# A change to a kernel

A Trainium2 kernel in Tile. Each change is traced through the code before it is run; then its result is given, and at the end why.

## The inputs

From the reference program:

~~~python
D_MODEL = 1024
BATCH = 1
SEQ = 1024
DEPTH = 2
CTX_LEN = 256
GRID_W = 64
Q_BLOCK = 128
ROPE_THETA = 10000.0
NORM_EPS = 1e-6
N_MIXERS = 2
GQA_HEADS = 16
GQA_KV_HEADS = 4
GQA_GROUP = GQA_HEADS // GQA_KV_HEADS
GQA_HEAD_DIM = 64
GQA_WIDTH = GQA_HEADS * GQA_HEAD_DIM
GQA_KV_WIDTH = GQA_KV_HEADS * GQA_HEAD_DIM
GQA_IN_COLS = 2 * GQA_KV_WIDTH + 2 * GQA_WIDTH
GQA_CTX_COLS = 2 * GQA_KV_WIDTH
MLA_HEADS = 16
MLA_NOPE = 64
MLA_ROPE = 32
MLA_V = 64
MLA_Q_LORA = 384
MLA_KV_LORA = 256
MLA_WIDTH = MLA_HEADS * MLA_V
MLA_CTX_COLS = MLA_KV_LORA + MLA_ROPE
MLA_IN_COLS = MLA_CTX_COLS + MLA_Q_LORA + MLA_WIDTH
kernel_name = "hybrid_gqa_mla_diffusion_block"
_drawn_inputs = setup_inputs
def setup_inputs(seed: int = 0) -> dict:
    key = jax.random.key(seed)
    ks = jax.random.split(key, 24)
    D = D_MODEL
    return {
        "x": _normal(ks[0], (BATCH, SEQ, D), 1.0),
        "c": _normal(ks[1], (BATCH, D), 1.0),
        "ctx": _normal(ks[2], (BATCH, CTX_LEN, D), 1.0),
        "c_ctx": _normal(ks[3], (D,), 1.0),
        "l0_w_mod": _normal(ks[4], (D, 3 * D), 0.5 * D ** -0.5),
        "l0_b_mod": _normal(ks[5], (3 * D,), 0.01),
        "l0_norm": _gain(ks[6], D),
        "l0_w_in": _normal(ks[7], (D, GQA_IN_COLS), D ** -0.5),
        "l0_q_norm": _gain(ks[8], GQA_HEAD_DIM),
        "l0_k_norm": _gain(ks[9], GQA_HEAD_DIM),
        "l0_w_out": _normal(ks[10], (GQA_WIDTH, D), GQA_WIDTH ** -0.5),
        "l1_w_mod": _normal(ks[11], (D, 3 * D), 0.5 * D ** -0.5),
        "l1_b_mod": _normal(ks[12], (3 * D,), 0.01),
        "l1_norm": _gain(ks[13], D),
        "l1_w_in": _normal(ks[14], (D, MLA_IN_COLS), D ** -0.5),
        "l1_kv_a_norm": _gain(ks[15], MLA_KV_LORA),
        "l1_w_kv_b": _normal(ks[16], (MLA_KV_LORA, MLA_HEADS * (MLA_NOPE + MLA_V)), MLA_KV_LORA ** -0.5),
        "l1_q_a_norm": _gain(ks[17], MLA_Q_LORA),
        "l1_w_q_b": _normal(ks[18], (MLA_Q_LORA, MLA_HEADS * (MLA_NOPE + MLA_ROPE)), MLA_Q_LORA ** -0.5),
        "l1_q_norm": _gain(ks[19], MLA_NOPE + MLA_ROPE),
        "l1_k_nope_norm": _gain(ks[20], MLA_NOPE),
        "l1_k_rope_norm": _gain(ks[21], MLA_ROPE),
        "l1_w_out": _normal(ks[22], (MLA_WIDTH, D), MLA_WIDTH ** -0.5),
    }
def setup_inputs(seed=0):
    import zlib
    import numpy as np
    out = dict(_drawn_inputs(seed))
    spreads = {}
    factors = {'ctx': 8.0,
     'c_ctx': 3.369,
     'l0_b_mod': 8.0,
     'l0_norm': 8.0,
     'l0_q_norm': 8.0,
     'l0_k_norm': 8.0,
     'l1_b_mod': 8.0,
     'l1_norm': 8.0,
     'l1_kv_a_norm': 8.0,
     'l1_q_a_norm': 8.0,
     'l1_w_q_b': 4.025,
     'l1_q_norm': 8.0,
     'l1_k_nope_norm': 8.0,
     'l1_k_rope_norm': 21.726}
    for name, (base, spread) in spreads.items():
        noise = np.random.default_rng([zlib.crc32(name.encode()), seed]).standard_normal(out[name].shape)
        drawn = base * np.exp(spread * noise) if base else spread * noise
        out[name] = __import__('jax').numpy.asarray(drawn.astype(out[name].dtype))
    for name, factor in factors.items():
        out[name] = (out[name] * factor).astype(out[name].dtype)
    return out
~~~

## The kernel

This version passes the check below. Parts that the changes do not touch are left out, as marked.

~~~python
from contextlib import ExitStack
import numpy as np
import concourse.bass as bass
import concourse.tile as tile
from concourse import mybir
from concourse.masks import make_identity
from concourse._compat import with_exitstack
F32 = mybir.dt.float32
F32R = mybir.dt.float32r
BF16 = mybir.dt.bfloat16
AF = mybir.ActivationFunctionType
ALU = mybir.AluOpType
AX = mybir.AxisListType
PSUM = bass.MemoryType.PSUM
DRAM = bass.MemoryType.DRAM
P = 128
D = 1024
KT = D // P
NL = 1024
NC = 256
NT = NL + NC
TL = NL // P
TT = NT // P
# ... lines 24 to 27 left out
def hybrid_kernel(ctx: ExitStack, tc: tile.TileContext, ins: dict, out: bass.AP):
# ... lines 29 to 35 left out
    rawp = ctx.enter_context(tc.tile_pool(name="raw", bufs=3))
# ... lines 37 to 46 left out
    x1d = dram.tile([NT, D], F32, name="x1d")
    gated = [dram.tile([2, D], F32, name=f"gated{i}") for i in range(2)]
# ... lines 49 to 59 left out
    vd = [dram.tile([n, TT, P, 256], F32, name=f"vd{n}") for n in (1, 4)]
    sgd = [dram.tile([8, P, NT], F32, name="sgd0"), dram.tile([8, P, NL], F32, name="sgd1")]
    od = [dram.tile([8, P, NT], F32, name="od0"), dram.tile([8, P, NL], F32, name="od1")]
    def in_order(engine):
        return tc.manual_schedule(engines={engine})
# ... lines 65 to 67 left out
    def mm3(ps, lh, ll, rh, rl, ks, first=True, last=True, between=None):
        ks = list(ks)
        for i, k in enumerate(ks):
            pe.matmul(ps, lhsT=lh(k), rhs=rh(k), start=first and i == 0, stop=False)
# ... lines 72 to 75 left out
    def staged(items, *stages):
        items = list(items)
        held = {}
        for t in range(len(items) + len(stages) - 1):
            for j, stage in enumerate(stages):
# ... lines 81 to 85 left out
    def rstd_of(small, ss, n, tag):
        w = ss.shape[-1]
        ms = small.tile([P, w], F32, name=tag + "_ms", tag=tag + "_ms")
        dve.tensor_scalar(ms, ss, 1.0 / n, EPS, op0=ALU.mult, op1=ALU.add)
# ... lines 90 to 101 left out
    def load_weight(w, kt, c0, cols, share=2, slot=None, todo=None):
# ... lines 103 to 108 left out
        for k in range(0, kt, step):
            for c in range(0, cols, wid):
                n = min(step, kt - k)
                def piece(k=k, n=n, c=c):
                    r = rawp.tile([P, 1024], F32, name="wraw", tag="wraw")
                    rv = r[:, : n * wid].rearrange("p (k n) -> p k n", n=wid)
                    ks, cs = slice(k, k + n), slice(c, c + wid)
# ... lines 116 to 128 left out
    A = [const.tile([P, KT, 2], F32, name=f"A{i}") for i in range(2)]
    Bv = [const.tile([P, KT, 2], F32, name=f"B{i}") for i in range(2)]
    class ModPart:
# ... lines 132 to 135 left out
        def load(self, k, m=1):
            c0 = self.sec * D + self.part * self.n
# ... lines 138 to 150 left out
        def end(self):
            l, sec, st, n = self.l, self.sec, self.st, self.n
            cs = slice(self.part * n, self.part * n + n)
            if sec == 2:
                brow = self.rowp.tile([P, 512], F32, name="modbrow", tag="w512")[:2, :n]
                for r in range(2):
                    sp.dma_start(brow[r:r + 1, :],
                                 ins[f"l{l}_b_mod"][2 * D + cs.start:2 * D + cs.stop].rearrange("(o n) -> o n", o=1))
                pg = self.ps_tp.tile([P, 512], F32, name="tp", tag="tp")[:2, :n]
                pe.matmul(pg, lhsT=fold, rhs=st["row"], start=True, stop=True)
                dve.tensor_add(brow, pg, brow)
                sp.dma_start(gated[l][:, cs], brow)
                return
            t = self.ps_tp.tile([P, 512], F32, name="tp", tag="tp")
            nk = n // P
            for k in range(nk):
                pe.matmul(t[:, 2 * k:2 * k + 2], lhsT=st["row"][:, k * P:(k + 1) * P], rhs=fold, start=True, stop=True)
            tv = t[:, :2 * nk].rearrange("p (k j) -> p k j", j=2)
            k0 = nk * self.part
            ks = slice(k0, k0 + nk)
            bias = colsT[:, l, 8 * sec + k0:8 * sec + k0 + nk].unsqueeze(2).broadcast_to([P, nk, 2])
            if sec == 0:
                dve.tensor_tensor(Bv[l][:, ks, :], tv, bias, op=ALU.add)
            else:
                nw = colsT[:, l, 24 + k0:24 + k0 + nk].unsqueeze(2).broadcast_to([P, nk, 2])
                s1 = const.tile([P, 4, 2], F32, name="mods1", tag="mods1")[:, :nk, :]
                dve.tensor_tensor(s1, tv, bias, op=ALU.add)
                dve.scalar_tensor_tensor(A[l][:, ks, :], s1, 1.0, nw, op0=ALU.add, op1=ALU.mult)
    class Plan:
# ... lines 180 to 183 left out
        def run(self):
            engines = mybir.EngineType
            with tc.manual_schedule(engines={engines.PE, engines.Activation, engines.DVE, engines.Pool, engines.SP}):
                for _, _, fn, args in sorted(self.todo, key=lambda e: e[:2]):
                    fn(*args)
    def norm_rows(xt, small):
        junk = small.tile([P, D], BF16, name="junk", tag="junk", bufs=1)
        ss = small.tile([P, 1], F32, name="xss", tag="xss")
        act.activation(junk, xt, AF.Square, accum_out=ss)
        rs = rstd_of(small, ss, D, "x")
        dve.tensor_scalar(xt, xt, rs, None, op0=ALU.mult)
    def modulate(l, pair, xs, hT, ps_tp, tmpp, share=2, k2s=range(KT // 2)):
        cond = 1 if pair == 4 else 0
        hh, hl = hT[cond]
        cs = slice(0, 256) if cond else slice(pair * 256, pair * 256 + 256)
        for k2 in k2s:
# ... lines 200 to 205 left out
            for kk in range(2):
                k = 2 * k2 + kk
                dve.tensor_scalar(h[:, kk * 256:(kk + 1) * 256], t[:, kk * 256:(kk + 1) * 256],
                                  A[l][:, k, cond:cond + 1], Bv[l][:, k, cond:cond + 1], op0=ALU.mult, op1=ALU.add)
# ... lines 210 to 213 left out
    def h_cols(hT, tt):
        hh, hl = hT[0 if tt < TL else 1]
        cs = slice((tt % TL) * P, (tt % TL + 1) * P)
        return (lambda k: hh[:, k, cs]), (lambda k: hl[:, k, cs])
    def alloc_hT(st, name, n):
# ... lines 219 to 221 left out
        return tiles.tile([P, KT, n], F32R, name="hh"), tiles.tile([P, KT, n], F32R, name="hl")
    def gate_slice(l, c, m, s0, n, w, hT, ps_mm, wk):
        hh, hl = hT[0 if s0 < NL else 1]
        hs = slice(s0 % NL, s0 % NL + n)
        ms = slice(m * P, (m + 1) * P)
        ps = ps_mm.tile([P, 512], F32, name="mm", tag="mm")
        mm3(ps[:, :n], lambda k: w[0][:, k, ms], lambda k: w[1][:, k, ms],
            lambda k: hh[:, k, hs], lambda k: hl[:, k, hs], range(KT))
        th = wk.tile([P, 512], F32, name="gth", tag="w512")
        act.activation(th[:, :n], ps[:, :n], AF.Tanh, scale=0.5)
        dve.scalar_tensor_tensor(th[:, :n], th[:, :n], 1.0, ps[:, :n], op0=ALU.add, op1=ALU.mult)
        sp.dma_start(sgd[l][4 * c + m, :, s0:s0 + n], th[:, :n])
    class Attention:
# ... lines 235 to 265 left out
        def load_v(self, u):
            key, w = u["vg"], self.ops["vw"]
            if key not in self.vcache:
                v = self.vp.tile([P, TT, w], F32, name="v", tag="v")
# ... lines 270 to 321 left out
        def do_scores(self, u, kt, p, between):
# ... lines 323 to 325 left out
            for j, (lh, rf) in enumerate(prods):
# ... lines 327 to 332 left out
        def pair_sum(self, p2):
            t = self.ap.tile([P, 1024], F32, name="acd", tag="acd", bufs=2)
            for n in range(2):
                ns = slice(n * 512, n * 512 + 512)
# ... lines 337 to 371 left out
        def finish(self, u):
# ... lines 373 to 377 left out
            def parts(dst):
                if lat:
                    r = slice(64 * u["par"], 64 * u["par"] + 64)
                    return [(slice(64 * n, 64 * n + 64), dst[u["pair"], r, 512 * n:512 * n + 512], lambda t: t)
                            for n in range(2)]
                g = u["g"]
                return [(slice(0, P), dst[2 * g:2 * g + 2, :, NL:].rearrange("a p n -> p a n"),
# ... lines 385 to 388 left out
            def total():
                t = s["av"]
                for i, part in enumerate(s["total"]):
# ... lines 392 to 398 left out
                self.later((4, spread), (6, scale), (9, store))
            def spread():
                nonlocal rb, sg
                rb = op.tile([P, 512], F32, name="rb", tag="rb", bufs=1)
                sg = op.tile([P, 512], F32, name="sg", tag="sg", bufs=1)
                for rows, src, view in parts(sgd[l]):
                    sp.dma_start(view(sg[rows, :]), src)
                for n in range(2):
                    sp.dma_start(rb[64 * n:64 * n + 64, :], rrow[n:n + 1, :].broadcast_to([64, 512]))
            def scale():
                pool.tensor_mul(rb, rb, sg)
                pool.tensor_mul(o, o, rb)
            def store():
                for rows, dst, view in parts(od[l]):
                    sp.dma_start(dst, view(o[rows, :]))
            self.totals.append(total)
        def run_turns(self):
            while self.turns:
                self.turns.pop(0)()
        def run(self, lead, ahead, extra, tail):
            count = lead
            parts = None
            with tc.manual_schedule(engines={mybir.EngineType.PE, mybir.EngineType.DVE, mybir.EngineType.Activation}):
                for t, u in enumerate(self.units):
                    kts = u["kts"]
                    for v in self.units[t:t + 2]:
                        self.load_v(v)
                    while self.started < min(t + 1 + ahead, len(self.units)):
                        self.start_unit()
                    whole = len(kts) > 4
                    cut = 6 if u is self.last_lat else 0
                    def one_more():
                        nonlocal count
                        count += 1
                        self.maxima(count, t + 1 + ahead)
                    for group in (kts[:cut], kts[cut:]):
                        if not group:
                            continue
                        end = group[-1] == kts[-1]
                        final = t == len(self.units) - 1 and end
                        p2s = [self.pp.tile([P, 2, 1024], F32, name="p", tag="p", bufs=5) for _ in range(len(group) // 2)]
                        ps = [p2[:, a, :] for p2 in p2s for a in range(2)]
                        late = not whole and t >= len(self.units) - 2
                        n1 = len(ps) - (4 if whole and end else 2 if late else 0)
                        for i, kt in enumerate(group):
                            self.run_deferred(self.step)
                            self.do_scores(u, kt, ps[i], one_more)
                            self.step += 1
                            if i < n1:
                                self.add_up(u, [ps[i]], [])
                        if final:
                            tail()
                        self.run_turns()
                        if late or final:
                            self.add_up(u, [], ps[n1:])
                        elif n1 < len(ps):
                            sums = [self.pair_sum(p2) for p2 in p2s[n1 // 2:]]
                            self.add_up(u, *(([], sums) if cut else (sums, [])))
                        if final:
                            self.run_deferred(self.step + 2)
                        while self.totals:
                            self.totals.pop(0)()
                        if t % 2 and end:
                            if parts:
                                parts()
                            parts = extra.pop(0)() if extra else None
                        self.do_av(u, group, ps)
                        self.step += (2 + len(group)) // 3
                while self.totals:
                    self.totals.pop(0)()
            self.run_deferred(self.step)
        def flush(self):
            self.run_deferred(1 << 30)
    def fetch_o(l, tt, r, ks):
        cs = slice(tt * P, (tt + 1) * P)
        sp.dma_start(r.rearrange("p (k n) -> p k n", n=P)[:, ks, :], od[l][ks, :, cs].rearrange("k p n -> p k n"))
    def fetch_first(l, n):
        rs = [rawp.tile([P, D], F32, name="oraw", tag="wraw") for _ in range(n)]
        for tt, r in enumerate(rs):
            fetch_o(l, tt, r, slice(0, KT - 1))
# ... lines 479 to 491 stand in the diff
                gb[cond] = gp.tile([P, D], F32, name="gb", tag="gb")
                sp.dma_start(gb[cond], gated[l][cond:cond + 1, :].broadcast_to([P, D]))
            sp.dma_start(t[2], resid(tt))
        def split_o(t, r, ks):
            oh, ol = t[:2]
            rv = r.rearrange("p (k n) -> p k n", n=P)[:, ks, :]
            act.copy(oh[:, ks, :], rv)
            dve.tensor_sub(ol[:, ks, :], rv, raw(oh[:, ks, :]))
        def mult(t, ks, first, last, halves=(0, 1)):
            oh, ol, xt, ys = t
            for n in halves:
                wh, wl = ws[n]
                mm3(ys[n], lambda k: oh[:, k, :], lambda k: ol[:, k, :],
                    lambda k: wh[:, k, :], lambda k: wl[:, k, :], ks, first, last)
        def add(tt, t):
            oh, ol, xt, ys = t
            cond = 0 if tt < TL else 1
            for n in range(2):
                ns = slice(n * 512, (n + 1) * 512)
                yt = op.tile([P, 512], F32, name="yt", tag="yt", bufs=2)
                dve.tensor_mul(yt, ys[n], gb[cond][:, ns])
                (dve if n else pool).tensor_add(xt[:, ns], xt[:, ns], yt)
                if tt == nt - 1 and by_half:
                    sink(tt, xt, ns)
# ... lines 516 to 547 stand in the diff
    w_in0 = ins["l0_w_in"]
    st0 = ExitStack()
    stP = ExitStack()
    ps_mm = stP.enter_context(tc.tile_pool(name="psmm0", bufs=4, space=PSUM, reuse_waits="tile"))
    stT = ExitStack()
    ps_tp = stT.enter_context(tc.tile_pool(name="pstp0", bufs=3, space=PSUM, reuse_waits="tile"))
    ps_mod = stT.enter_context(tc.tile_pool(name="psmod0", bufs=1, space=PSUM, reuse_waits="tile"))
    right = dict(side="right", reuse_waits="tile")
    lat = st0.enter_context(tc.tile_pool(name="hlat0", bufs=1, reuse_waits="tile"))
    pad(lat, 96)
    hT = [(lat.tile([P, KT, NL], F32R, name="hh"), lat.tile([P, KT, NL], F32R, name="hl")), None]
    s32 = stT.enter_context(tc.tile_pool(name="conds", bufs=1, **right)).tile([P, KT, 32], F32, name="s32")
    pool.memset(s32, 0.0)
    stR, stM, stX = ExitStack(), ExitStack(), ExitStack()
    small = stR.enter_context(tc.tile_pool(name="sml0", bufs=3, **right))
    wk = stR.enter_context(tc.tile_pool(name="wk0", bufs=6, **right))
    tab = stR.enter_context(tc.tile_pool(name="tab0", bufs=1, **right))
    sg2 = []
    xp = stX.enter_context(tc.tile_pool(name="xp0", bufs=4, **right))
    mp = [stM.enter_context(tc.tile_pool(name="modw", bufs=1, reuse_waits="tile"))]
    plan = Plan()
    def cond_load():
        rows = wk.tile([P, 512], F32, name="condrows", tag="w512")[:16, :P]
        act.dma_start(rows[0:8, :], ins["c"][0].rearrange("(a p) -> a p", p=P))
        act.dma_start(rows[8:16, :], ins["c_ctx"].rearrange("(a p) -> a p", p=P))
        return rows
    def cols_load():
        rows = wk.tile([P, 512], F32, name="colrows", tag="w512")[:64, :P]
        for l in range(2):
            act.dma_start(rows[32 * l:32 * l + 24, :], ins[f"l{l}_b_mod"].rearrange("(a p) -> a p", p=P))
            act.dma_start(rows[32 * l + 24:32 * l + 32, :], ins[f"l{l}_norm"].rearrange("(a p) -> a p", p=P))
        return rows
    def cond_setup(rows):
        dve.reduce_sum(fold, ident.rearrange("p (j i) -> p i j", j=4)[:, 0:2, :], axis=AX.X)
        t = ps_tp.tile([P, 512], F32, name="tp", tag="tp")[:, :16]
        pe.transpose(t, rows, ident[:16, :16])
        th = const.tile([P, 16], F32, name="condth")
        act.activation(th, t, AF.Tanh, scale=0.5)
        u = const.tile([P, 16], F32, name="condu")
        dve.scalar_tensor_tensor(u, th, 1.0, t, op0=ALU.add, op1=ALU.mult)
        dve.tensor_scalar(s32[:, :, 0:2], u.rearrange("p (j k) -> p k j", k=KT), 0.5, None, op0=ALU.mult)
    def cols_setup(rows):
        t = ps_tp.tile([P, 512], F32, name="tp", tag="tp")[:, :64]
        pe.transpose(t, rows, ident[:64, :64])
        dve.tensor_copy(colsT, t.rearrange("p (l j) -> p l j", l=2))
    xs = {}
    def x_load(tt):
        if tt in (4, 5):
            xs[tt] = mp[0].tile([P, 4, 256], F32, name="mraw", tag="mraw", bufs=4).rearrange("p k n -> p (k n)")
        else:
            xs[tt] = xp.tile([P, D], F32, name="xt", tag="xt")
        sp.dma_start(xs[tt], x_in[tt * P:(tt + 1) * P, :] if tt < TL else ctx_in[(tt - TL) * P:(tt - TL + 1) * P, :])
    def x_norm(tt, t, steps=(0, 1.0, 1.7)):
        st = {}
        def squares():
            junk = small.tile([P, D], BF16, name="junk", tag="junk", bufs=1)
            st["ss"] = small.tile([P, 1], F32, name="xss", tag="xss")
            act.activation(junk, xs[tt], AF.Square, accum_out=st["ss"])
        def root():
            st["rs"] = rstd_of(small, st["ss"], D, "x")
        def scale():
            dve.tensor_scalar(xs[tt], xs[tt], st["rs"], None, op0=ALU.mult)
        for d, fn in zip(steps, (squares, root, scale)):
            plan.at(t + d, fn)
    def mod_group(pair, g, t, ts, on_act, low, d=0.45):
        cond = 1 if pair == 4 else 0
        cs = slice(0, 256) if cond else slice(pair * 256, pair * 256 + 256)
        st = {}
        def turn():
            st["t"] = ps_tp.tile([P, 512], F32, name="tp", tag="tp")
            for kk in range(2):
                for j in range(2):
                    k = 2 * g + kk
                    pe.transpose(st["t"][:, kk * 256 + j * P: kk * 256 + (j + 1) * P],
                                 xs[2 * pair + j][:, k * P:(k + 1) * P], ident)
        def scale():
            st["h"] = wk.tile([P, 512], F32, name="hmod", tag="w512")
            for kk in range(2):
                k = 2 * g + kk
                dst, src = (v[:, kk * 256:(kk + 1) * 256] for v in (st["h"], st["t"]))
# ... lines 628 to 630 left out
                else:
                    dve.tensor_scalar(dst, src, a, b, op0=ALU.mult, op1=ALU.add)
# ... lines 633 to 643 left out
    def tab_alloc():
        for nm in ("k", "q"):
            t = tab.tile([P, 2, TL, 64], F32, name=f"rope_{nm}")
# ... lines 647 to 649 left out
    def tab_load():
        sp.dma_start(tabs["q"][3], ins["rope0"].rearrange("p (a t d) -> p a t d", a=2, t=TL))
    def tab_cos(nm):
        cw, _, w, _ = tabs[nm]
        pool.tensor_mul(cw, tabs["q"][0], w.unsqueeze(1).broadcast_to([P, TL, 64]))
    def tab_sin(nm):
        _, sw, w, _ = tabs[nm]
        for h in range(2):
            for s_ in range(2):
                o_ = h * 32 + s_ * 16
                i_ = h * 32 + (1 - s_) * 16
                pool.tensor_mul(sw[:, :, o_:o_ + 16], tabs["q"][1][:, :, o_:o_ + 16],
                                w[:, i_:i_ + 16].unsqueeze(1).broadcast_to([P, TL, 16]))
    ws = {}
    def weight(nm, c0, begin, loads, splits, shares=(2, 2, 2, 2)):
        pieces, held = [], []
        def alloc():
            ws[nm] = load_weight(w_in0, KT, c0, 512, 2, todo=pieces)
# ... lines 668 to 672 left out
    def products(nm, tt, i):
        if i == 0:
            acc[nm, tt] = ps_mm.tile([P, 512], F32, name="mm", tag="mm")
# ... lines 676 to 678 left out
    def finish_tile(nm, tt, e, nh, tabset, dst_h, dst_l, pair0, late=0):
# ... lines 680 to 690 left out
        def gains():
# ... lines 692 to 699 left out
            if tt < TL:
# ... lines 701 to 714 left out
        cs = slice(tt * P, (tt + 1) * P)
# ... lines 716 to 741 left out
    def gate_tile(c, m, s0, slot):
        n = min(512, NT - s0)
        hs = slice(s0 % NL, s0 % NL + n)
        ms = slice(m * P, (m + 1) * P)
        step = 2 * 512 // n
        st = {}
        def part(k0):
            if k0 == 0:
                st["ps"] = ps_mm.tile([P, 512], F32, name="mm", tag="mm")
            hh, hl = hT[0 if s0 < NL else 1]
            w = ws[f"g{c}"]
            mm3(st["ps"][:, :n], lambda k: w[0][:, k, ms], lambda k: w[1][:, k, ms],
                lambda k: hh[:, k, hs], lambda k: hl[:, k, hs], range(k0, k0 + step), k0 == 0, k0 + step == KT)
# ... lines 755 to 757 left out
        def times():
            th = st["th"]
            dve.scalar_tensor_tensor(th[:, :n], th[:, :n], 1.0, st["ps"][:, :n], op0=ALU.add, op1=ALU.mult)
        def store():
            sp.dma_start(sgd[0][4 * c + m, :, s0:s0 + n], st["th"][:, :n])
        for i in range(KT // step):
            plan.at(slot + i, part, i * step)
        e = slot + KT // step
# ... lines 766 to 782 left out
    def mod_rows(sec, q, t, rows, end, second=0.05):
# ... lines 784 to 787 left out
        plan.at(us(end), m.end)
    plan.at(us(0), lambda: rows.update(cond=cond_load(), cols=cols_load()))
    mod_load(0, 0, 0.1)
    for tt in range(2):
# ... lines 792 to 826 left out
    for g, times in enumerate(((18.6, 21.27, 23.95, 25.5), (27.6, 29.2, 30.8, 32.3), (34.5, 36.7, 38.3, 39.8),
                               (41.2, 42.6, 44.0, 45.4))):
        for tt in range(4):
            plan.at(us(times[tt]), products, "kv", tt, g)
    def context_room():
        stM.close()
        cxt = st0.enter_context(tc.tile_pool(name="hctx0", bufs=1, reuse_waits="tile"))
        hT[1] = (cxt.tile([P, KT, NC], F32R, name="hhc"), cxt.tile([P, KT, NC], F32R, name="hlc"))
# ... lines 835 to 839 left out
    for tt in (4, 5):
# ... lines 841 to 844 left out
    for tt in (6, 7):
# ... lines 846 to 851 left out
    for tt in (8, 9):
        plan.at(15.7, x_load, tt)
        x_norm(tt, 30 + 3 * (tt - 8), (0, 1, 3))
    for tt in range(4):
        kv_tile(tt, (12.6, 13.8, 15.4, 17.7)[tt])
    slot = 16
    for tts in (range(6), range(6, TT)):
        for tt in tts:
# ... lines 860 to 869 left out
        for tt in tts:
# ... lines 871 to 873 left out
    for tt in range(TT):
# ... lines 875 to 882 left out
    for l, sec in ((0, 2), (1, 0), (1, 1), (1, 2)):
        for half in range(2):
            mh = ModPart(l, sec, half, 512, lambda: mp[0], 8, wk, ps_mod, ps_tp)
            for k in range(KT):
# ... lines 887 to 890 left out
            plan.at(at_step + 12.1, mh.end)
# ... lines 892 to 899 left out
    def l0_load(u, at):
        kp = at.kp
        g = u["g"]
        r = slice(64 * (g % 2), 64 * (g % 2) + 64)
# ... lines 904 to 916 left out
        if lat:
            h = u["h"]
            r = slice(64 * (h % 2), 64 * (h % 2) + 64)
# ... lines 920 to 922 left out
        else:
            for par in range(2):
                r = slice(64 * par, 64 * par + 64)
                cs = slice(512 * par, 512 * par + 512)
# ... lines 927 to 932 left out
    def l0_scores(s, kt):
        ks = slice(kt * P, (kt + 1) * P)
# ... lines 935 to 937 left out
    for g in range(4):
        of_g = []
        for j in range(2):
            for par in range(2):
                of_g.append(dict(kind="lat", g=g, h=4 * g + 2 * j + par, pair=2 * g + j, par=par,
                                 vg=(0, 0), vc=64 * g, kts=list(range(TT))))
        units += of_g
    ctxu = [dict(kind="ctx", g=g, vg=(0, 0), vc=64 * g, kts=[8, 9]) for g in range(4)]
    for g, pos in ((0, 4), (1, 9), (3, 18), (2, 19)):
        units.insert(pos, ctxu[g])
    at = Attention(0, units, dict(scale=0.125, load=l0_load, scores=l0_scores, kbufs=2, qbufs=3, vw=256))
    stE = ExitStack()
    with tc.tile_pool(name="wkg0a", bufs=4, **right) as wkg:
        for m in range(2, 4):
            for s0 in range(0, NT, 512):
                gate_slice(0, 0, m, s0, min(512, NT - s0), ws["g0"], hT, ps_mm, wkg)
    at.open_early(stE)
    at.start_unit()
    pieces = []
    wo = [load_weight(ins["l0_w_out"], KT, 0, 512, 0, todo=pieces)]
    with tc.tile_pool(name="wkg0b", bufs=2, **right) as wkg:
        for m in range(4):
            for s0 in range(0, NT, 512):
                gate_slice(0, 1, m, s0, min(512, NT - s0), ws["g1"], hT, ps_mm, wkg)
                if m or s0 == 1024:
                    at.maxima(at.done + 4, 2)
                at.step += 1
                at.run_turns()
                if s0 == 512:
                    pieces.pop(0)()()
    stP.close()
    st0.close()
    wo.append(load_weight(ins["l0_w_out"], KT, 512, 512, 0, todo=pieces))
    stL, stLP = ExitStack(), ExitStack()
    at.open_late(stL, stLP)
    first = []
    at.run(28, 3, pieces, lambda: first.extend(fetch_first(0, 2)))
    stLP.close()
    stE.close()
    w_in1 = ins["l1_w_in"]
    stl, stc, stP = ExitStack(), ExitStack(), ExitStack()
    stT = ExitStack()
    rpsum = dict(space=PSUM, reuse_waits="tile")
    ps_mm = stP.enter_context(tc.tile_pool(name="psmm1", bufs=4, **rpsum))
    ps_tp = stT.enter_context(tc.tile_pool(name="pstp1", bufs=4, **rpsum))
    stQ, stK = ExitStack(), ExitStack()
    qtab = stQ.enter_context(tc.tile_pool(name="tab1b", bufs=1, **right))
    xcp = stK.enter_context(tc.tile_pool(name="xc1", bufs=2, **right))
    gains1 = qtab.tile([P, 768], F32, name="gains1")
    rope1 = qtab.tile([P, 2 * TL * 32 + 1], F32, name="rope1")
    pad(qtab, 220)
    def tables1():
        sp.dma_start(gains1, ins["gains1"].broadcast_to([P, 768]))
        sp.dma_start(rope1, ins["rope1"])
    with ExitStack() as st:
        xp = st.enter_context(tc.tile_pool(name="xpp0", bufs=3, **right))
        gp = st.enter_context(tc.tile_pool(name="gp0", bufs=1, **right))
        wk = st.enter_context(tc.tile_pool(name="wk1a", bufs=2, **right))
        small = st.enter_context(tc.tile_pool(name="sml1a", bufs=3, **right))
        pad(small, 224)
        stO = ExitStack()
        op = stO.enter_context(tc.tile_pool(name="opp0", bufs=3, **right))
        hold = []
        hT1 = []
        def flush(upto):
            while len(hold) >= upto and hold:
                pair, xs = hold.pop(0)
                modulate(1, pair, xs, hT1, ps_tp, wk)
        xs_of = {}
        def sink0(tt, xt):
            if tt < TL:
                sp.dma_start(x1d[tt * P:(tt + 1) * P, :], xt)
            norm_rows(xt, small)
            xs_of.setdefault(tt // 2, []).append(xt)
            if tt == 3:
                tables1()
            if tt % 2 == 0:
                flush(1)
            elif tt < TL:
                hold.append((tt // 2, xs_of[tt // 2]))
        def started0():
            at.flush()
            stL.close()
# ... lines 1021 to 1027 stand in the diff
    def proj1(tt, w, cols):
        ps = ps_mm.tile([P, 512], F32, name="mm", tag="mm")
        lh, ll = h_cols(hT, tt)
        mm3(ps[:, :cols], lh, ll, lambda k: w[0][:, k, :], lambda k: w[1][:, k, :], range(KT))
        return ps
    w_qa, w_q, w_kva, w_kr = (gains1[:, a:b] for a, b in ((0, 384), (384, 480), (480, 736), (736, 768)))
    cosB, sinB = (rope1[:, a * TL * 32:(a + 1) * TL * 32].rearrange("p (t d) -> p t d", t=TL) for a in range(2))
    w_kn = rope1[:, 2 * TL * 32:]
    done_q = {}
    with ExitStack() as st:
        wk = st.enter_context(tc.tile_pool(name="wk1b", bufs=3, **right))
        sg2 = st.enter_context(tc.tile_pool(name="stg1a", bufs=2, **right))
        latp = st.enter_context(tc.tile_pool(name="latp1a", bufs=3, **right))
        small = st.enter_context(tc.tile_pool(name="sml1b", bufs=3, **right))
        plan = Plan()
        def weight1(slot, w, kt, c0, cols, order, begin, splits, share=2):
            pieces, held = [], {}
            def alloc():
                slot.extend(load_weight(w, kt, c0, cols, share, todo=pieces))
            plan.at(begin, alloc)
            for n, i in enumerate(order):
                plan.at(begin + 0.01 * n, lambda i=i: held.update({i: pieces[i]()}))
                plan.at(splits[n], lambda i=i: held[i]())
        wkvr, wkvb, wqa = [], [], []
        weight1(wkvr, w_in1, KT, 0, 288, range(3), -20, (-5, -4, -3))
        weight1(wkvb, ins["l1_w_kv_b"], 2, 0, 2048, (0, 2, 1, 3), -2.9, (1.5, 5, 8.7, 10.35), 1)
        def group(k2):
            modulate(1, 4, xs_of[4], hT, ps_tp, wk, 2, (k2,))
        for k2, b in enumerate((25.5, 35.5, 45.5, 55.5)):
            plan.at(b, group, k2)
        def compress(tt, b):
            st = {}
            def mult():
                st["ps"] = proj1(tt, wkvr, 288)
            def squares():
                ps = st["ps"]
                st["ss"] = ss = small.tile([P, 2], F32, name="kvss", tag="kvss")
                sq = wk.tile([P, 512], F32, name="sq", tag="w512")
                act.activation(sq[:, :256], ps[:, :256], AF.Square, accum_out=ss[:, 0:1])
                act.activation(sq[:, 256:288], ps[:, 256:288], AF.Square, accum_out=ss[:, 1:2])
            def power():
                ss = st["ss"]
                ms = small.tile([P, 2], F32, name="kvms", tag="kvms")
                dve.tensor_scalar(ms[:, 0:1], ss[:, 0:1], 1.0 / 256, EPS, op0=ALU.mult, op1=ALU.add)
                dve.tensor_scalar(ms[:, 1:2], ss[:, 1:2], 1.0 / 32, EPS, op0=ALU.mult, op1=ALU.add)
                st["rs"] = small.tile([P, 2], F32, name="kvrs", tag="kvrs")
                pool.tensor_tensor(st["rs"], ms, mhalf[:, :2], op=ALU.pow)
            def gains():
                ps, rs = st["ps"], st["rs"]
                st["kn"] = kn = wk.tile([P, 288], F32, name="kvn", tag="kvn", bufs=2)
                dve.scalar_tensor_tensor(kn[:, 256:288], ps[:, 256:288], rs[:, 1:2], w_kr, op0=ALU.mult, op1=ALU.mult)
                dve.scalar_tensor_tensor(kn[:, :256], ps[:, :256], rs[:, 0:1], w_kva, op0=ALU.mult, op1=ALU.mult)
                if tt < TL:
                    r_ = kn[:, 256:288]
                    t2 = small.tile([P, 2, 2, 8], F32, name="krt2", tag="krt2")
                    rv = r_.rearrange("p (a s d) -> p a s d", a=2, s=2)
                    sv = sinB[:, tt, :].rearrange("p (a s d) -> p a s d", a=2, s=2)
                    for s_ in range(2):
                        pool.tensor_mul(t2[:, :, s_, :], rv[:, :, 1 - s_, :], sv[:, :, s_, :])
                    t3 = small.tile([P, 32], F32, name="krt3", tag="krt3")
                    pool.tensor_mul(t3, r_, cosB[:, tt, :])
                    pool.tensor_add(r_, t3, t2.rearrange("p a s d -> p (a s d)"))
            plan.at(b, mult)
            plan.at(b + 3.3, squares)
            plan.at(b + 4.4, power)
            plan.at(b + 5.2, gains)
            return st
        def latent(tt, st, b):
            cs = slice(tt * P, (tt + 1) * P)
            def turn():
                kn = st["kn"]
                st["tp"] = tp = ps_tp.tile([P, 512], F32, name="tp", tag="tp")
                for j in range(2):
                    pe.transpose(tp[:, j * P:(j + 1) * P], kn[:, j * P:(j + 1) * P], ident)
                pe.transpose(tp[:32, 256:384], kn[:, 256:288], ident)
            def parts():
                tp = st["tp"]
                st["kvh"] = latp.tile([P, 2, P], F32R, name="kvh", tag="lat_h")
                st["kvl"] = latp.tile([P, 2, P], F32R, name="kvl", tag="lat_l")
                split(st["kvh"], st["kvl"], tp[:, :256].rearrange("p (a n) -> p a n", a=2))
# ... lines 1108 to 1114 left out
        def expand(tt, st, g2, b):
            hs = slice(8 * g2, 8 * g2 + 8)
            g = st[g2] = {}
            def mult(c):
                kvh, kvl = st["kvh"], st["kvl"]
                wh, wl = (w.rearrange("p k (h c d) -> p k h c d", c=2, d=64) for w in wkvb)
                g[c] = ps_mm.tile([P, 512], F32, name="mmkv"[:3 + c], tag="mm")
# ... lines 1122 to 1144 left out
        def store(tt, st, g2, b):
            cs = slice(tt * P, (tt + 1) * P)
# ... lines 1147 to 1162 left out
        for p_ in range(TT + 3):
            b = (0, 3.3, 6.6)[p_] if p_ < 3 else 10 * p_ - 12
            if p_ < TT:
                sts[p_] = compress(p_, b)
            if 0 <= p_ - 1 < TT:
                latent(p_ - 1, sts[p_ - 1], (9.9, 11.2)[p_ - 1] if p_ < 3 else b + 3.3)
            for g2 in range(2):
                if 0 <= p_ - 2 < TT:
                    expand(p_ - 2, sts[p_ - 2], g2, b + (5 if p_ < 3 else 3.7) + 3.2 * g2)
                if 0 <= p_ - 3 < TT:
                    store(p_ - 3, sts[p_ - 3], g2, b + 6.4 + 3.2 * g2)
        def q_first(tt, b):
# ... lines 1175 to 1183 left out
            def gains():
                done_q[tt] = qn = rawp.tile([P, 1024], F32, name="qan", tag="wraw")[:, :384]
# ... lines 1186 to 1190 left out
        weight1(wqa, w_in1, KT, 288, 384, range(4), 81.3, (82.5, 85.2, 88.5, 91.5))
# ... lines 1192 to 1195 left out
    def l1_load(u, at):
        qp, kp = at.qp, at.kp
        h = u["h"]
        r = slice(64 * (h % 2), 64 * (h % 2) + 64)
# ... lines 1200 to 1211 left out
    def l1_scores(s, kt):
        ks = slice(kt * P, (kt + 1) * P)
# ... lines 1214 to 1217 left out
    for p_ in range(8):
        for par in range(2):
            h = 2 * p_ + par
            units.append(dict(kind="lat", h=h, pair=p_, par=par, vg=(h // 4, 128 * (h // 2 % 2)), vc=64 * par,
                              kts=list(range(TT))))
# ... lines 1223 to 1225 left out
    with ExitStack() as st:
# ... lines 1227 to 1232 left out
        cwq = tab.tile([P, TL, 96], F32, name="cwq")
        swq = tab.tile([P, TL, 32], F32, name="swq")
        dve.tensor_copy(cwq[:, :, 0:64], w_q[:, 0:64].unsqueeze(1).broadcast_to([P, TL, 64]))
        pool.tensor_mul(cwq[:, :, 64:96], cosB, w_q[:, 64:96].unsqueeze(1).broadcast_to([P, TL, 32]))
        for h in range(2):
            for s_ in range(2):
                o_ = h * 16 + s_ * 8
                i_ = h * 16 + (1 - s_) * 8
                pool.tensor_mul(swq[:, :, o_:o_ + 8], sinB[:, :, o_:o_ + 8],
                                w_q[:, 64 + i_:64 + i_ + 8].unsqueeze(1).broadcast_to([P, TL, 8]))
# ... lines 1243 to 1253 left out
        def q_latent(tt, qn):
            cs = slice(tt * P, (tt + 1) * P)
# ... lines 1256 to 1264 left out
        def q_fetch(tt, _):
            cs = slice(tt * P, (tt + 1) * P)
# ... lines 1267 to 1271 left out
        def q_expand(tt, c, w, lat):
            qah, qal = lat
            held = []
            for q4 in range(2):
                ns = slice(384 * q4, 384 * q4 + 384)
                ps = ps_mm.tile([P, 512], F32, name="mm", tag="mm")
# ... lines 1278 to 1298 left out
        def q_store(tt, c, held):
            cs = slice(tt * P, (tt + 1) * P)
# ... lines 1301 to 1312 left out
        wg = load_weight(w_in1, KT, 672, 512)
# ... lines 1314 to 1318 left out
        def gate(plan):
            def fn(tt, held):
                for _ in range(plan[tt]):
                    gate_slice(1, 0, *todo_g.pop(0), 512, wg, hT, ps_mm, wk)
# ... lines 1323 to 1325 left out
        staged(range(TL), q_compress, q_latent, later, expand(0), gate((0, 0, 0, 0, 0, 1, 1, 1)), later, store(0))
        wqb.append(load_weight(ins["l1_w_q_b"], 3, 768, 768))
        wg1 = load_weight(w_in1, KT, 1184, 512)
        staged(range(TL), q_fetch, expand(1), gate((0, 1, 0, 1, 0, 1, 1, 1)), store(1))
# ... lines 1330 to 1333 left out
    wo = [load_weight(ins["l1_w_out"], KT, 0, 512, 0, todo=pieces)]
    with tc.tile_pool(name="wkg1", bufs=4, **right) as wkg:
        at.start_unit()
        for c, m, s0 in [(0, *v) for v in todo_g] + [(1, *v) for v in slices]:
            gate_slice(1, c, m, s0, 512, (wg, wg1)[c], hT, ps_mm, wkg)
# ... lines 1339 to 1346 left out
    wo.append(load_weight(ins["l1_w_out"], KT, 512, 512, 0, todo=pieces))
    stL, stLP = ExitStack(), ExitStack()
    at.open_late(stL, stLP)
    first = []
    at.run(28, 2, pieces, lambda: first.extend(fetch_first(1, 3)))
    stLP.close()
    stE.close()
    with ExitStack() as st:
        op = st.enter_context(tc.tile_pool(name="opp1", bufs=4, **right))
        xp = st.enter_context(tc.tile_pool(name="xpp1", bufs=3, **right))
        gp = st.enter_context(tc.tile_pool(name="gp1", bufs=1, **right))
        ps_y = st.enter_context(tc.tile_pool(name="psy1", bufs=6, **rpsum))
        def sink1(tt, xt, ns=slice(0, D)):
            sp.dma_start(out[0, tt * P:(tt + 1) * P, ns], xt[:, ns])
# ... lines 1361 to 1363 left out
        out_proj(1, wo, lambda tt: x1d[tt * P:(tt + 1) * P, :], sink1, TL, op, lambda tt: xp, gp, ps_y, first, started1, True)
# ... lines 1365 to 1367 left out
def _rope(rot_dim):
# ... lines 1369 to 1377 left out
    return np.ascontiguousarray(t.reshape(2, TL, P, rot_dim).transpose(2, 0, 1, 3).reshape(P, -1))
def kernel(**inputs):
# ... lines 1380 to 1384 left out
    for i, d in enumerate((64, 32)):
# ... lines 1386 to 1391 left out
    out = nc.dram_tensor("out_0", (1, NL, D), F32, kind="ExternalOutput").ap()
# ... lines 1393 to 1396 left out
~~~

## The check

Each version is built for the chip and then run in the instruction-level simulator with its race detector on. The run must end, and the outputs must be finite and agree with the reference within bounds. A version can fail by a data race, a semaphore race, a deadlock, NaN or inf, wrong values, a read of memory that it has not written, or a refusal by the build. The simulator fills memory that was never written with NaN and refuses most reads of bytes that still belong to an earlier tile. Tile gives a tile its slot at its first write; tiles of one tag take their slots in the order in which the code first writes them, while other ready work may be reordered; a deadlock over slots is found when the kernel is built. The race detector takes semaphore waits and drains, with what follows from them, as order. Queue order serves between TensorE's matmuls and transposes, except in the row-tile case below; on another engine it does not order a compute instruction's write after an earlier compute instruction's read, whatever the distance. It also counts as data races, when nothing orders them, two engines on one PSUM bank and 32-partition quadrant, reads included; two matmuls from different row tiles of one tiling mode into one bank and quadrant; and two Pool instructions in which different Q7 cores both read or both write the same 16 partitions, the cores being counted from each operand's start partition. A wait on an engine's compute instruction covers its earlier compute instructions. Most reads of SBUF or PSUM bytes last written under another tensor's name are refused, padding included.

## Change 1, to the kernel above

~~~diff
--- before.py
+++ after.py
@@ -479,13 +479,22 @@
         return rs
     def out_proj(l, ws, resid, sink, nt, op, xp, gp, ps_y, first, started, by_half):
         gb = {}
-        together = len(first)
+        together, ahead = len(first), not l
         def load(tt):
             oh = op.tile([P, KT, P], F32R, name="oh", tag="oh")
             ol = op.tile([P, KT, P], F32R, name="ol", tag="ol")
-            xt = xp(tt).tile([P, D], F32, name="xt", tag="xt")
+            xt = None if ahead else xp(tt).tile([P, D], F32, name="xt", tag="xt")
             ys = [ps_y.tile([P, 512], F32, name="y", tag="mm") for _ in range(2)]
-            return oh, ol, xt, ys
+            return [oh, ol, xt, ys]
+        raws = {}
+        def fetch(tt):
+            if tt < nt:
+                raws[tt] = rawp.tile([P, D], F32, name="oraw", tag="wraw")
+                fetch_o(l, tt, raws[tt], slice(0, KT))
+        xts = {}
+        def x_begin(tt):
+            xts[tt] = xp(tt).tile([P, D], F32, name="xt", tag="xt")
+            load_x(tt, (None, None, xts[tt]))
         def load_x(tt, t):
             cond = 0 if tt < TL else 1
             if cond not in gb:
@@ -516,32 +525,56 @@
             if not (tt == nt - 1 and by_half):
                 sink(tt, xt)
         ready = [load(tt) for tt in range(together)]
+        if ahead:
+            for tt in range(together):
+                x_begin(tt)
+                ready[tt][2] = xts[tt]
+            fetch(together)
+            x_begin(together)
         for tt, t in enumerate(ready):
             split_o(t, first[tt], slice(0, KT - 1))
         started()
         for tt, t in enumerate(ready):
             fetch_o(l, tt, first[tt], slice(KT - 1, KT))
             split_o(t, first[tt], slice(KT - 1, KT))
-        for tt, t in enumerate(ready):
-            load_x(tt, t)
+        if ahead:
+            fetch(together + 1)
+            fetch(together + 2)
+        else:
+            for tt, t in enumerate(ready):
+                load_x(tt, t)
         for t in ready:
             mult(t, range(KT - 1), True, False)
+        def end(tt, t):
+            add(tt, t)
+            if ahead:
+                fetch(tt + together + 2 if tt else nt)
+                if tt >= together and tt % 2 == 0:
+                    for i in (tt + 1, tt + 2):
+                        if i < nt:
+                            x_begin(i)
+                    if tt + 3 == nt - 1:
+                        x_begin(nt - 1)
         for tt in range(together):
             mult(ready[tt], range(KT - 1, KT), False, True)
-            add(tt, ready[tt])
+            end(tt, ready[tt])
         pair = {}
         for tt in range(together, nt):
             t = load(tt)
-            r = rawp.tile([P, D], F32, name="oraw", tag="wraw")
-            fetch_o(l, tt, r, slice(0, KT))
+            if ahead:
+                r, t[2] = raws[tt], xts[tt]
+            else:
+                r = rawp.tile([P, D], F32, name="oraw", tag="wraw")
+                fetch_o(l, tt, r, slice(0, KT))
             split_o(t, r, slice(0, KT))
-            load_x(tt, t)
-            if nt > TL and tt >= TL:
+            if not ahead:
+                load_x(tt, t)
+            if ahead and tt >= TL:
                 pair[tt] = t
                 mult(t, range(KT), True, True, (0,))
                 continue
             mult(t, range(KT), True, True)
-            add(tt, t)
+            end(tt, t)
         for tt, t in pair.items():
             mult(t, range(KT), True, True, (1,))
             add(tt, t)
@@ -1021,7 +1054,8 @@
             hT1.append(alloc_hT(stl, "hlat1", NL))
         def resid0(tt):
             return x_in[tt * P:(tt + 1) * P, :] if tt < TL else ctx_in[(tt - TL) * P:(tt - TL + 1) * P, :]
-        out_proj(0, wo, resid0, sink0, TT, op, lambda tt: xp if tt < TL else xcp, gp, ps_mm, first, started0, False)
+        with in_order(mybir.EngineType.SP):
+            out_proj(0, wo, resid0, sink0, TT, op, lambda tt: xp if tt < TL else xcp, gp, ps_mm, first, started0, False)
         stO.close()
         hT1.append(alloc_hT(stc, "hctx1", NC))
     hT = hT1
~~~

### Trace

1. The hunks in order.
- H1: `ahead = not l`, true for layer 0 only. `load` allocates no `xt` when ahead and returns a list. New `fetch` (tag `wraw`, `rawp` bufs=3) and `x_begin` (tag `xt` in `xp`, bufs=3, or `xcp`, bufs=2; `gb` in `gp`, bufs=1).
- H2: before the first splits: `x_begin(0)`, `x_begin(1)`, `fetch(2)`, `x_begin(2)`. After the last splits: `fetch(3)`, `fetch(4)`. New `end` prefetches `wraw` and `xt` tiles. The main loop takes `raws[tt]`, `xts[tt]`. The pair test becomes `ahead and tt >= TL`.
- H3: layer 0's `out_proj` runs under `in_order(SP)`, a manual schedule of the SP queue.

2. Layer 1. `l=1` gives `ahead` false. `load` allocates `xt`, the `else` branches repeat the old lines, `end` reduces to `add`. The old pair test `nt > TL` was false at nt=8; `ahead` is false as well. Nothing moves in this layer.

3. Constants for layer 0: `fetch_first(0, 2)` gives together=2; nt=TT=10; TL=8; KT=8.

4. Does every `raws[tt]` exist before use? `fetch(together)` gives 2; then 3 and 4. `end(0)` calls `fetch(nt)`, stopped by `if tt < nt`. `end(tt)` fetches tt+4: end(1) 5, end(2) 6, end(3) 7, end(4) 8, end(5) 9; end(6), end(7) ask for 10, 11 and do nothing. Tiles 2..9 are each fetched once, ahead of trip tt.

5. Does every `xts[tt]` exist? 0, 1, 2 at the start. end(2): 3, 4 (2+3=5, not 9). end(4): 5, 6. end(6): 7, 8, and `tt + 3 == nt - 1` holds at 9, so 9 as well. All ten are begun once, before `t[2] = xts[tt]` reads them. No key is missing.

6. Early read of `od[0]`. `fetch(2)` reads `od[0][0:8, :, 256:384]` with `slice(0, KT)`, and it is issued before `started()`, which runs `at.flush()`. `fetch_first` reads only `slice(0, KT - 1)`, and k=7 of tiles 0, 1 is fetched after `started()`. Is k=7 of columns 256:384 stored by then?
- Unit order: 16 latent units, then inserts at 4, 9, 18, 19. Result: the last latent units h14, h15 (pair 7) at positions 16, 17; ctx g3 at 18; ctx g2 at 19.
- `store` for a latent unit writes `dst[pair, r, 512n:512n+512]`; a ctx unit writes columns `NL:` only. Columns 256:384 of k=7 come from units 16 and 17.
- `total` of unit 17 is popped in the `while self.totals` of unit 18 at the earliest, at step S, and defers `store` by 9. Steps after it: `(2+2)//3` = 1 after unit 18's `do_av`, 2 for unit 19's two `kts`, so `tail()` falls at S+3, `run_deferred(self.step + 2)` reaches S+5, and the closing `run_deferred(self.step)` stands at S+4.
- S+9 is not reached, so unit 17's store is left for `at.flush()`, if `later` counts from `self.step`; its body is left out. This agrees with the passing code holding k=7 back until after `started()`.
- For unit 16, its total is popped in unit 17, at the latest before the last `do_av`; the k ≤ 6 stores are older and `fetch_first` depends on them already.

7. Consequence. In trace order `fetch(2)` comes before the store of `od[0][7, 64:128, 0:512]`. Tile derives dependencies from access history in trace order, so the later store is a write after this read, and SP now also keeps the fetch ahead of the store. No earlier line writes those rows: every (pair, par) is stored once. `fetch(2)` therefore reads DRAM bytes of `od0` that were never written. They hold NaN by the fill rule. The path onward: `split_o` of tile 2, `mm3` over `range(KT)`, `ys`, `dve.tensor_mul(yt, ...)`, `xt`, `x1d` rows 256:384, and then all of layer 1. This occurs at run time only, so the build comes first.

8. Slots of `wraw` (3). Live at entry: `first[0]`, `first[1]`; the weight pieces popped in `at.run` come before. `fetch(2)` takes the third slot. `fetch(3)` can take `first[0]`'s slot once that is released: its last reader is `split_o(..., slice(KT-1, KT))`, fed by an SP fetch earlier in order. `fetch(4)` likewise can take `first[1]`'s slot. `fetch(5)` in end(1) needs `raws[2]` released, that is `split_o` of trip 2. That split needs `oh`/`ol` number 2 (`op` bufs=3, free) and `raws[2]`, which is earlier on SP. ACT and DVE are outside the manual set, so the split can go ahead of its trace place. SP waits, nothing later on SP feeds it. `fetch(6)` in end(2) needs split 3: `oh` 3 takes `oh` 0's slot after `mult(0)`; no SP instruction behind is needed. The same shift holds to `fetch(9)` in end(5), which needs split 6 and `mult(3)`.

9. Slots of `xt` in `xp` (3). Tiles 0, 1, 2 fill them. `modulate` of pair 0 is traced by `flush(1)` in `sink0(2)`, and it releases 0 and 1. `x_begin(3)`, `x_begin(4)` follow it in end(2). It needs adds 0, 1 and the `x1d` stores 0, 1, all earlier on SP. At end(4): pair 1 (tiles 2, 3) is modulated, 5 and 6 take those slots while 4 is live. At end(6): pair 2 frees 4, 5; tile 7 takes one. Tiles 8, 9 fill `xcp`'s two slots. The order holds.

10. Slot of `gb` (`gp` bufs=1, tag `gb`). `gb[0]` is loaded in `x_begin(0)` and read by `dve.tensor_mul(yt, ys[n], gb[cond][:, ns])` for tt=0..7. `x_begin(8)` in end(6) has cond=1 and allocates `gb[1]` with the same tag. Its DMA needs the single slot, released only after add(7). In the old code `load_x(8)` came after add(7); now it comes before trip 7. Can add(7) finish without anything behind that DMA on SP?
- SP order in end(6): `x1d` store 6, DMA `xts[7]`, DMA `gb[1]`, DMA `xts[8]`, DMA `xts[9]`, then in `sink0(7)` the store 7.
- The `gb[0]` readers in add(7) need `ys` 7, from `mult(7)`, from split 7, from `raws[7]` (end(3)). `yt` (bufs=2) recycles after the adds into `xts[6]`, `xts[7]`, both loaded ahead of `gb[1]`.
- `ys`: 4 `mm` slots, two per tile; `ys` 7 takes tile 5's after add(5).
- Store 7 sits behind `gb[1]`, but the release of `gb[0]` does not wait for it.
The chain ends without a cycle: the `gb[0]` readers in add(7) need nothing that stands behind `gb[1]` on SP.

11. `started0`. `at.flush()` now lies under SP's fixed order: `spread` and `store` DMAs behind `x_begin(0..2)` and `fetch(2)`. These loads need free slots and the stores, traced earlier, of what they read. Whether the new pools on the right side wait on space of closed pools (`stE`) depends on lines left out; `stL` closes only after the flush. Space does not grow: no new tag, no new bufs.

12. Weighing. The slot chains of steps 8 to 10 close, so a build deadlock is not shown; step 11 leaves a small opening. The fault of steps 6 and 7 is certain on every schedule provided `later` counts from the current step: `fetch(together)` reads k=7 before `at.flush()` traces its store. The read is ordered, so no race is expected. The bytes are unwritten DRAM of the right name, which the simulator fills with NaN rather than refuses as another tile's; a refusal of the read is the second possibility. The expected first failure is NaN in `raws[2]`, carried into `x1d` and the output.

Verdict before the run: it produces NaN or inf (chance of passing: 22 in 100).

### Result

The version produced NaN or inf.

~~~text
NonfiniteError: od0_97 has 8192 nan elements, 6.25%
~~~

## Trying a fix

Steps 6 and 7 found it. `fetch(2)` reads 8 x 128 x 128 = 131072 elements of `od0`; 8192, or 6.25%, are rows 64:128 of k=7, 64 x 128, unit 17's unstored half. Only that k must wait for `started()`.

~~~diff
--- before.py
+++ after.py
@@ -488,8 +488,8 @@
             return [oh, ol, xt, ys]
         raws = {}
-        def fetch(tt):
+        def fetch(tt, ks=slice(0, KT)):
             if tt < nt:
                 raws[tt] = rawp.tile([P, D], F32, name="oraw", tag="wraw")
-                fetch_o(l, tt, raws[tt], slice(0, KT))
+                fetch_o(l, tt, raws[tt], ks)
         xts = {}
         def x_begin(tt):
@@ -530,5 +530,5 @@
                 x_begin(tt)
                 ready[tt][2] = xts[tt]
-            fetch(together)
+            fetch(together, slice(0, KT - 1))
             x_begin(together)
         for tt, t in enumerate(ready):
@@ -539,4 +539,5 @@
             split_o(t, first[tt], slice(KT - 1, KT))
         if ahead:
+            fetch_o(l, together, raws[together], slice(KT - 1, KT))
             fetch(together + 1)
             fetch(together + 2)
~~~

The early fetch of tile 2 now takes k=0..6, whose 512-column stores `fetch_first` already relies on, and k=7 follows the flush. Later fetches already stand after `started()`. No tile or slot is added, and the simulator was reached, so the slot order had been built. One small SP transfer is new. The remaining risk is a race or wrong value behind the first stop, which no run has yet examined; it looks small. Chance of passing: 88 in 100.

The patched version passed the check.

The pass confirms that holding back k=7 of tile 2 suffices and that fetching k=0..6 before `started()` is sound. It cures the fault; what it gives up is the early fetch of one k. The try calls the missing elements "rows 64:128 of k=7": the message names no rows, and that reading, though likely, rests on left-out lines. No other printed place needs the mend. The patched version was not run on a chip.

## Why change 1 failed

The rule comes from Tile's dependency tracking: a read waits only for writes traced before it, so a store traced later is ordered behind the read. The original kernel was protected because `fetch_first` reads `slice(0, KT - 1)` and every read of k=7 follows `started()`.

A chip would be harmed too (not run): by the code's order the DMA takes whatever HBM held, and those bytes enter `mm3` for tile 2.

The trace in hindsight. One detail is off: step 12 expected the first failure in `raws[2]`, and the message names `od0`, the source of the fetch. Steps 6 and 7 decided it and hold. Step 6 rested on left-out lines (the body of `later`, where `finish` is called); the count of half a k slice supports it and suggests that unit 16's store came in time. The check stopped at `od0` itself, so that run did not follow the path to `x1d` in steps 7 and 12. The message settles step 12's doubt: unwritten `od0` bytes are reported as NaN, not refused. The version built, which closes step 11's opening and agrees with the slot chains of steps 8 to 10. The patched version passed, so no second fault lay behind the first.

To carry over. When a prefetch from a DRAM scratch tile moves earlier in trace order, check that every store to the bytes it reads is traced before it, deferred stores issued by a later flush included. A neighbouring fetch that leaves out one slice, such as `slice(0, KT - 1)`, may mark a part not yet written.
